# A change to a kernel

A Trainium2 kernel in raw Bass. Each change is traced through the code before it is run; then its result is given, and at the end why.

## The inputs

From the reference program:

~~~python
D_MODEL = 2048
BATCH = 1
SEQ = 512
DEPTH = 1
PLE_DIM = 256
D_CONV = D_MODEL // 2
CONV_K = 3
D_REC = D_MODEL // 2
HG_HEAD_DIM = 128
HG_HEADS = D_REC // HG_HEAD_DIM
HG_VDIM = D_REC // HG_HEADS
CHUNK = 64
EPS = 1e-6
LB_FLOOR = 1e-30
IN_SPLITS = [D_CONV, D_CONV, D_CONV, D_CONV,
             D_REC, D_REC, D_REC, D_REC,
             D_MODEL, D_MODEL]
IN_COLS = sum(IN_SPLITS)
ATTN_WIDTH = D_MODEL // 2
HEAD_DIM_ATTN = 128
N_HEADS_ATTN = ATTN_WIDTH // HEAD_DIM_ATTN
DILATION_PATTERNS = ((128, 1), (512, 4), (2048, 16))
RET_WIDTH = D_MODEL // 2
N_HEADS_RET = 4
RET_V_DIM = RET_WIDTH // N_HEADS_RET
RET_QK_DIM = RET_V_DIM // 2
RET_CHUNK = 128
MIX_WIDTH = ATTN_WIDTH + RET_WIDTH
IN_SPLIT_SIZES = (ATTN_WIDTH, ATTN_WIDTH, ATTN_WIDTH, ATTN_WIDTH,
                  N_HEADS_RET * RET_QK_DIM, N_HEADS_RET * RET_QK_DIM, RET_WIDTH, RET_WIDTH)
IN_PROJ_WIDTH = sum(IN_SPLIT_SIZES)
NORM_EPS = 1e-6
MASK_VALUE = -1e30
_drawn_inputs = setup_inputs
def setup_inputs(seed=0):
    out = dict(first_inputs(seed))
    for name, value in second_inputs(seed + 1).items():
        if name != "x":
            out[name + "_2"] = value
    return out
def setup_inputs(seed=0):
    import zlib
    import numpy as np
    out = dict(_drawn_inputs(seed))
    spreads = {}
    factors = {'norm_mix_g': 3.964,
     'hg_norm_g': 8.0,
     'ple_norm_g': 8.0,
     'final_norm_g': 2.703,
     'norm_gain_2': 8.0,
     'b_ada_2': 3.572,
     'final_gain_2': 2.844}
    for name, (base, spread) in spreads.items():
        noise = np.random.default_rng([zlib.crc32(name.encode()), seed]).standard_normal(out[name].shape)
        drawn = base * np.exp(spread * noise) if base else spread * noise
        out[name] = __import__('jax').numpy.asarray(drawn.astype(out[name].dtype))
    for name, factor in factors.items():
        out[name] = (out[name] * factor).astype(out[name].dtype)
    return out
~~~

## The kernel

This version passes the check below. Parts that the changes do not touch are left out, as marked.

~~~python
from collections import deque
import numpy as np
import concourse.bass as bass
from concourse import mybir
F32 = mybir.dt.float32
F32R = mybir.dt.float32r
F16 = mybir.dt.float16
U16 = mybir.dt.uint16
ALU = mybir.AluOpType
ACT = mybir.ActivationFunctionType
S = 512
D = 2048
EPS = 1e-6
# ... lines 14 to 24 left out
for _n, _w in [("mix_g", 16), ("conv", 24), ("lb", 8), ("hg_g", 8), ("ple_g", 16), ("fin_g", 16),
# ... lines 26 to 29 left out
class Signal:
    def __init__(self, nc, name, by=1):
        self.sem, self.by, self.n, self.at = nc.alloc_semaphore(name), by, 0, {}
    def step(self, *events):
        self.n += self.by
        for e in events:
            assert e not in self.at, e
            self.at[e] = self.n
        return self.by
# ... lines 39 to 41 left out
    def wait_ge(self, signal, value):
        if self.met.get(signal, 0) < value:
            self.e.wait_ge(signal.sem, value)
            self.met[signal] = value
# ... lines 46 to 150 left out
HALF = [slice(0, 256), slice(256, 512)]
# ... lines 152 to 162 left out
def build(nc, xT, pT, vec, logits, cst, masks, ident, w_in, w_a, w_b, w_o, w_gate, w_proj,
# ... lines 164 to 166 left out
    T, A, V, G, Y = (Engine(e) for e in (nc.tensor, nc.scalar, nc.vector, nc.gpsimd, nc.sync))
    base = 16512
    def sb(name, shape, dt, at):
        return nc.alloc_sbuf_tensor_at(name, [128] + shape, dt, offset=base + at)
    RAW = sb("RAW", [NRAW, 2, 512], F32, 0)
    WH = sb("WH", [NSPL, 2, 512], F32R, 16384)
    WL = sb("WL", [NSPL, 2, 512], F32R, 28672)
# ... lines 174 to 180 stand in the diff
    MOD = sb("MOD", [48], F32, C0 + 3072 + 4 * NVEC)
    SM = sb("SM", [96], F32, C0 + 3264 + 4 * NVEC)
    LOGI = sb("LOGI", [8], F32, C0 + 3648 + 4 * NVEC)
    W0 = C0 + 3680 + 4 * NVEC
    def vcol(name, j):
        a, w = VEC[name]
        assert j < w
        return VV[:, a + j:a + j + 1]
# ... lines 189 to 191 left out
    bank = [nc.alloc_psum_tensor(f"bank{i}", [128, 512], F32) for i in range(8)]
    dense = Signal(nc, "dense_matmuls")
    side = Signal(nc, "side_matmuls")
# ... lines 195 to 213 left out
    def take(n, low, high):
        got = [b for b in age if shared[0] or low <= b < high][:n]
# ... lines 216 to 219 left out
    def special_bank(key, by, event):
        b = take(1, NDENSE, 8)[0]
        banks[key] = b
        was, held[b] = held[b], (by, event)
        return bank[b], was
# ... lines 225 to 227 left out
    def pe_dense(name, xh, xl, ready, swap=False, kmap=None, fed=False, cols=slice(0, 512)):
# ... lines 229 to 234 left out
        for k in range(nk):
# ... lines 236 to 243 left out
            for q, i, parts in work:
# ... lines 245 to 253 left out
                for j in parts:
# ... lines 255 to 265 left out
                    ins = nc.tensor.matmul(bank[b][:, cols], l, r[:, cols], start=first, stop=final)
                    done = [(name, i)] * (j == 2 and q == nk - 1)
                    done += [("unit", n)] * (j == 2 and k % 2 == 1 and (q, i) == work[-1][:2])
                    if done:
                        ins.then_inc(dense.sem, dense.step(*done))
# ... lines 271 to 274 left out
    def act_dense(name, feed=None, ahead=2):
        for k in range(NK[name]):
            n = FIRST[name] + k // 2
            while made["hi"] < hi_upto(n, k):
                m = made["hi"]
                made["hi"] += 1
                if m == 0:
                    yield from feed.upto(1)
                    A.wait_ge(ld["w0"], (yield ld["w0"], 0))
                    nc.scalar.copy(WH[:, 0, 0], RAW[:, 0, 0]).then_inc(hi.sem, hi.step("first"))
                    A.wait_ge(raw[0], (yield raw[0], 0))
                    nc.scalar.copy(WH[:, 0, 1], RAW[:, 0, 1]).then_inc(hi.sem, hi.step(0))
# ... lines 287 to 290 left out
                nc.scalar.copy(WH[:, m % NSPL], RAW[:, m % NRAW]).then_inc(hi.sem, hi.step(m))
# ... lines 292 to 296 left out
    def dve_dense(name, feed=None, ahead=2):
        for k in range(NK[name]):
            n = FIRST[name] + k // 2
            while made["lo"] < lo_upto(n, k):
                m = made["lo"]
                made["lo"] += 1
                if m == 0:
                    yield from feed.upto(1)
                    for k2, event in ((0, "first"), (1, 0)):
                        V.wait_ge(hi, (yield hi, event))
                        nc.vector.tensor_tensor(WL[:, 0, k2], RAW[:, 0, k2], WH[:, 0, k2].bitcast(F32), ALU.subtract
                                                ).then_inc(lo.sem, lo.step(event))
# ... lines 309 to 312 left out
                nc.vector.tensor_tensor(WL[:, m % NSPL], RAW[:, m % NRAW], WH[:, m % NSPL].bitcast(F32),
                                        ALU.subtract).then_inc(lo.sem, lo.step(m))
# ... lines 315 to 328 left out
    def sp_dense(name):
        for k in range(NK[name]):
            n = FIRST[name] + k // 2
            while made["load"] < load_upto(n, k):
# ... lines 333 to 341 stand in the diff
        nc.scalar.activation(y, m, ACT.Ln).then_inc(act.sem, act.step((key, "ln")))
        A.wait_ge(act, (yield act, (key, "ln")))
        nc.scalar.activation(y, y, ACT.Exp, scale=-0.5).then_inc(act.sem, act.step((key, "y")))
    def rsqrt_dve(key, scale, m, y, t, eps=EPS):
        V.wait_ge(side, (yield side, (key, "sum")))
        nc.vector.tensor_scalar(m, bank[banks[key]][:, :], scale, eps, ALU.mult, ALU.add
# ... lines 348 to 360 left out
    SC = sb("SC", [5, 512], F32, 73728 + 11 * 2048)
# ... lines 362 to 370 left out
    VN = sb("VN", [4, 512], F32, W0 + 24576)
    O = sb("O", [8, 512], F32, W0 + 32768)
    YA = sb("YA", [8, 512], F32, W0 + 49152)
    CGB = sb("CGB", [4, 514], F32, W0 + 65536)
# ... lines 375 to 380 stand in the diff
    CH = [slice(128 * c, 128 * c + 128) for c in range(4)]
    def feed_raw_act():
        A.wait_ge(ld["vec"], (yield ld["vec"], 0))
        for k in range(16):
            A.wait_ge(xload[k], (yield xload[k], 0))
            nc.scalar.activation(XH1[:, k], X0[:, k], ACT.Copy, scale=vcol("mix_g", k)
                                 ).then_inc(xhi.sem, xhi.step(("raw", k)))
            for j in range(max(k - 2, 0) if k < 11 else k - 1, 16 if k == 15 else k if k > 9 else k - 1):
                if j > 4:
                    A.wait_ge(dve, (yield dve, ("acc0", j - 4)))
                nc.scalar.activation(SC[:, SQ_AT[j % 4] if j else 2], X0[:, j], ACT.Square
# ... lines 392 to 401 left out
    def feed_raw_dve():
        V.wait_ge(ld["vec"], (yield ld["vec"], 0))
        for k in range(16):
            V.wait_ge(xhi, (yield xhi, ("raw", k)))
            nc.vector.scalar_tensor_tensor(
                out=XL1[:, k], in0=X0[:, k], scalar=vcol("mix_g", k), in1=XH1[:, k].bitcast(F32),
                op0=ALU.mult, op1=ALU.subtract).then_inc(xlo.sem, xlo.step(("raw", k)))
            for j in range(k - 2, 16 if k == 15 else k - 1):
                if j > 0:
# ... lines 411 to 413 left out
                    nc.vector.tensor_tensor(SC[:, 2], SC[:, 2], SC[:, SQ_AT[j % 4]], ALU.add
                                            ).then_inc(dve.sem, dve.step(("acc0", j)))
            yield
    def feed_h_act():
        for k in range(16):
            A.wait_ge(dve, (yield dve, ("nrm", k)))
            nc.scalar.activation(XH[:, k], X0[:, k], ACT.Copy, scale=vcol("mix_g", k)
                                 ).then_inc(xhi.sem, xhi.step(("h", k)))
            yield
    def feed_h_dve():
        for k in range(17):
# ... lines 425 to 430 left out
            if k > 0:
                V.wait_ge(xhi, (yield xhi, ("h", k - 1)))
                nc.vector.scalar_tensor_tensor(
                    out=XL[:, k - 1], in0=X0[:, k - 1], scalar=vcol("mix_g", k - 1),
                    in1=XH[:, k - 1].bitcast(F32), op0=ALU.mult, op1=ALU.subtract
# ... lines 436 to 454 left out
    def norm0_pe():
# ... lines 456 to 459 left out
        T.wait_ge(dve, (yield dve, "ones"))
        ones_sum(b, SC[:, 2], ("r0", "sum"))
# ... lines 462 to 469 left out
    def bound_dve():
        V.wait_ge(ld["vec"], (yield ld["vec"], 0))
        nc.vector.tensor_tensor(T8, vall("lb"), vall("lb"), ALU.subtract).then_inc(dve.sem, dve.step("lb0"))
# ... lines 473 to 477 left out
        nc.vector.tensor_tensor(LBV, T8, T8, ALU.subtract).then_inc(dve.sem, dve.step("lb3"))
# ... lines 479 to 490 left out
    FU = [EE[:, 0], EE[:, 1], XX[:, 0], XX[:, 1]]
# ... lines 492 to 547 left out
    def forget_dve(half):
# ... lines 549 to 555 left out
        for i in range(4):
            V.wait_ge(dense, (yield dense, (("fl", half), i)))
            src = bank[banks["fl", half][i]][:, :]
            if half:
                nc.vector.tensor_copy(LF[:, i], src).then_inc(ev_d.sem, ev_d.step((("fl", half), i)))
            else:
                nc.vector.tensor_tensor(LF[:, i], src, R0[:, :], ALU.mult
# ... lines 563 to 572 left out
        for i in range(4):
            V.wait_ge(act, (yield act, ("f_ln", half, i)))
            nc.vector.scalar_tensor_tensor(out=FT[i], in0=LF[:, i], scalar=0.0, in1=FT[i], op0=ALU.min,
                                           op1=ALU.subtract).then_inc(dve.sem, dve.step(("f_ls", half, i)))
# ... lines 577 to 590 left out
    def hgrn_pe(i, hh):
# ... lines 592 to 599 left out
        def diagonal():
# ... lines 601 to 603 left out
            for n in range(8):
                y = 64 * (n % 2)
                t = slice(64 * n, 64 * n + 64)
                ins = nc.tensor.matmul(b[y:y + 64, t], kk[:, t], q[:, t], start=True, stop=True, tile_position=(0, y))
            ins.then_inc(side.sem, side.step(("prod", hh, 0)))
        def within_halves(lev):
# ... lines 610 to 612 left out
            for n in range(8):
                y = 64 * (n % 2)
                t = XX[:, lev % 3, 64 * n:64 * n + 64]
                ins = nc.tensor.matmul(b[y:y + 64, 32 * n:32 * n + 32].rearrange("p (n x) -> p n x", x=h), t,
                                       late(t, lev), start=True, stop=True, tile_position=(0, y))
            ins.then_inc(side.sem, side.step(("prod", hh, lev)))
        def across_halves():
            b = yield from product_bank(7)
            T.wait_ge(dve, (yield dve, ("xl", hh, 7)))
            for c in range(4):
                ins = nc.tensor.matmul(b[0:64, 64 * c:64 * c + 64], XX[:, 1, 128 * c:128 * c + 64],
                                       XX[:, 1, 128 * c + 64:128 * c + 128], start=True, stop=True,
                                       tile_position=(0, 0))
            ins.then_inc(side.sem, side.step(("prod", hh, 7)))
        def across_chunks():
# ... lines 628 to 631 left out
            nc.tensor.matmul(b[:, CH[1]], XX[:, 2, CH[2]], XX[:, 2, CH[3]], start=True, stop=True
                             ).then_inc(side.sem, side.step(("prod", hh, 8)))
# ... lines 634 to 636 left out
            nc.tensor.matmul(b[:, end], XX[:, 0, CH[1]], XX[:, 0, end], start=True, stop=True
                             ).then_inc(side.sem, side.step(("prod", hh, 9)))
# ... lines 639 to 657 left out
        b2, was = special_bank(("hn", hh), dve, (("hn", hh), "m"))
# ... lines 659 to 663 left out
        for c in range(4):
            ins = nc.tensor.matmul(b[:, 128 * c:512], VN[:, c, 128 * i:128 * i + 128], AT[:, 640 * c:512 * c + 512],
                                   start=c == 0, stop=c == 3)
# ... lines 667 to 674 stand in the diff
        half = hh // 4
        lf, r = LF[:, i], RR[:, :]
        def take(lev):
            A.wait_ge(side, (yield side, ("prod", hh, lev)))
            b = bank[banks["prod", hh, lev]]
            if hh:
                A.wait_ge(side, (yield side, ("av", hh - 1)))
            else:
                A.wait_ge(pool, (yield pool, "at0"))
            if lev == 8:
                nc.scalar.copy(AT[:, 128:256], b[:, 0:128]).then_inc(act.sem, act.step())
                nc.scalar.copy(AT[:, 1408:1536], b[:, 128:256]).then_inc(act.sem, act.step(("take", hh, 8)))
            else:
                av = AT[:, 0:1024].rearrange("p (c t) -> p c t", c=2)[:, :, 256:512]
                nc.scalar.copy(av, b[:, :].rearrange("p (c t) -> p c t", c=2)
                               ).then_inc(act.sem, act.step(("take", hh, 9)))
        for lev in range(1, 10):
            h = 1 << (lev - 1)
            E = EE[:, lev % 2]
# ... lines 694 to 704 left out
            elif lev == 1:
                A.wait_ge(dve, (yield dve, (("hn", hh - 1), "r")))
            else:
                A.wait_ge(side, (yield side, (("hn", hh - 1), "sum")))
# ... lines 709 to 714 left out
            nc.scalar.activation(vw(E)[:, :, :h], vw(r)[:, :, :h], ACT.Exp
                                 ).then_inc(act.sem, act.step(("low", hh, lev)))
# ... lines 717 to 719 left out
        yield from take(9)
        yield
# ... lines 722 to 727 stand in the diff
        yield
    def hgrn_dve(i, hh):
        half = hh // 4
        lf, kk, q, r = LF[:, i], KK[:, i], Q[:, i], RR[:, :]
        def take(lev):
            b = bank[banks["prod", hh, lev]]
            if lev == 0:
                at, src = ATD, b[:, :].rearrange("p (c t) -> p c t", c=4)
                msk = MASK[:, 0].unsqueeze(1).broadcast_to([128, 4, 128])
                V.wait_ge(ld["msk"], (yield ld["msk"], 0))
                if hh:
                    V.wait_ge(side, (yield side, ("av", hh - 1)))
                else:
                    V.wait_ge(pool, (yield pool, "at0"))
            else:
                h = 1 << (lev - 1)
                at = ATD.rearrange("p c (n x) -> p c n x", x=2 * h)[:, :, :, h:]
                src = b[:, 0:256].rearrange("p (c n x) -> p c n x", c=4, x=h)
                msk = late(MASK[:, lev], lev).unsqueeze(1).broadcast_to([128, 4, 64 // h, h])
                V.wait_ge(dve, (yield dve, ("take", hh, lev - 1)))
            V.wait_ge(side, (yield side, ("prod", hh, lev)))
            nc.vector.copy_predicated(at, msk, src).then_inc(dve.sem, dve.step(("take", hh, lev)))
        for lev in range(1, 10):
            h, u = 1 << (lev - 1), lev % 2
            E, X = EE[:, u], XX[:, lev % 3]
# ... lines 753 to 757 left out
            if lev > 3:
                V.wait_ge(side, (yield side, ("prod", hh, lev - 3)))
# ... lines 760 to 763 left out
            V.wait_ge(act, (yield act, ("low", hh, lev)))
# ... lines 765 to 778 left out
                yield from take(lev - 3)
                yield from take(lev - 2)
            yield
# ... lines 782 to 787 stand in the diff
        nc.vector.scalar_tensor_tensor(
            out=O[:, hh], in0=bank[banks["av", hh]][:, :], scalar=vcol("hg_g", hh), in1=XX[:, 1],
            op0=ALU.mult, op1=ALU.mult).then_inc(dve.sem, dve.step(("o", hh)))
# ... lines 791 to 798 left out
    SGT = sb("SGT", [512], F32, C0 + 1024)
    def conv_dve(half):
        for i in range(4):
            j = 4 * half + i
            V.wait_ge(ev_d, (yield ev_d, (("xa", half), i)))
            nc.vector.tensor_scalar(YA[:, j], CGB[:, i, 0:512], vcol("conv", j), None, ALU.mult
                                    ).then_inc(dve.sem, dve.step(("conv0", j)))
            V.wait_ge(dve, (yield dve, ("conv0", j)))
            nc.vector.scalar_tensor_tensor(out=YA[:, j], in0=CGB[:, i, 1:513], scalar=vcol("conv", 8 + j),
# ... lines 808 to 811 left out
            nc.vector.scalar_tensor_tensor(out=YA[:, j], in0=CGB[:, i, 2:514], scalar=vcol("conv", 16 + j),
# ... lines 813 to 816 left out
    def silu_act(name, tmp):
        for i in range(4):
# ... lines 819 to 824 left out
            nc.scalar.activation(TMP[:, i % 2], bank[banks[name][i]][:, :], ACT.Sigmoid
                                 ).then_inc(act.sem, act.step(("silu", name, i)))
    def silu_dve(name, dst, ready):
        for i in range(4):
            V.wait_ge(act, (yield act, ("silu", name, i)))
            nc.vector.tensor_tensor(TMP[:, i % 2], TMP[:, i % 2], bank[banks[name][i]][:, :], ALU.mult
# ... lines 831 to 836 left out
    def split_act(tag, dst, src, made_by, gone=None):
        for k in range(len(made_by)):
# ... lines 839 to 841 left out
            nc.scalar.copy(dst[:, k], src[:, k]).then_inc(xhi.sem, xhi.step((tag, k)))
            yield
    def split_dve(tag, dst, src, high, n):
        for k in range(n):
            V.wait_ge(xhi, (yield xhi, (tag, k)))
            nc.vector.tensor_tensor(dst[:, k], src[:, k], high[:, k].bitcast(F32), ALU.subtract
# ... lines 848 to 912 left out
    XT = sb("XT", [16, 512], F32, W0 + 49152)
    X1 = sb("X1", [16, 512], F32, W0)
    PH = sb("PH", [2, 512], F32R, W0 + 32768)
# ... lines 916 to 921 stand in the diff
    WG = sb("WG", [5, 128], F32, W0 + 49152)
    R1, R12 = NN[:, 1], NN[:, 3]
    GG = SM[:, 64:80]
# ... lines 925 to 930 left out
    def feed_g_act():
        for k in range(16):
            A.wait_ge(dve, (yield dve, ("gn", k)))
            A.wait_ge(dense, (yield dense, (("wo", 3), 3)))
            nc.scalar.activation(XH[:, k], GT[:, k % 4], ACT.Copy, scale=vcol("ple_g", k)
                                 ).then_inc(xhi.sem, xhi.step(("g", k)))
            yield
    def feed_g_dve():
        for k in range(17):
            if k < 16:
                V.wait_ge(dve, (yield dve, ("r_ple", "r")))
                if k < 4:
                    V.wait_ge(side, (yield side, ("r_ple", "sum")))
# ... lines 944 to 948 left out
            if k > 0:
                V.wait_ge(xhi, (yield xhi, ("g", k - 1)))
                nc.vector.scalar_tensor_tensor(
                    out=XL[:, k - 1], in0=GT[:, (k - 1) % 4], scalar=vcol("ple_g", k - 1),
                    in1=XH[:, k - 1].bitcast(F32), op0=ALU.mult, op1=ALU.subtract
# ... lines 954 to 963 left out
    def feed_h2_dve():
        for k in range(17):
# ... lines 966 to 977 left out
            if k > 0:
                V.wait_ge(xhi, (yield xhi, ("h2", k - 1)))
                nc.vector.scalar_tensor_tensor(
                    out=XL[:, k - 1], in0=GT[:, (k - 1) % 4], scalar=MOD[:, k - 1:k],
                    in1=XH[:, k - 1].bitcast(F32), op0=ALU.add, op1=ALU.subtract
# ... lines 983 to 990 left out
    def spill_dve():
        V.wait_ge(dve, (yield dve, ("r_1", "r")))
        V.wait_ge(pool, (yield pool, ("acc2", 11)))
        for k in range(16):
            V.wait_ge(dve, (yield dve, ("h2n", min(k + 1, 15))))
            nc.vector.scalar_tensor_tensor(out=X1[:, k], in0=X1[:, k], scalar=vcol("fin_g", k), in1=R1,
# ... lines 997 to 1011 left out
    PT = sb("PT", [4, 512], F32, W0 + 65536)
    PP = sb("PP", [2, 512], F32, W0 + 73728)
    TB = sb("TB", [TOEP], F32, W0 + 77824)
    TN = sb("TN", [4, 512], F32, W0 + 81408)
    CT = sb("CT", [2, TOEP], F16, W0 + 89600)
# ... lines 1017 to 1022 stand in the diff
        for c in range(4):
            if c == 0:
# ... lines 1025 to 1029 left out
            nc.tensor.matmul(b[:, :], YY[:, 9 + 2 * r, 128 * c:128 * c + 128], YY[:, 8 + 2 * r],
                             start=True, stop=True).then_inc(side.sem, side.step(("rs", r, c)))
            yield
        for u in range(2):
# ... lines 1034 to 1039 left out
            for c in range(4):
                ins = nc.tensor.matmul(b[:, :], V2[:, c, 256 * r + 128 * u:256 * r + 128 * u + 128], PT[:, c],
                                       start=c == 0, stop=c == 3)
                if c == 3:
                    ins.then_inc(side.sem, side.step(("rv", r, u)))
            yield
# ... lines 1046 to 1053 stand in the diff
    def retention_act(r, left):
        A.wait_ge(ld["cst"], (yield ld["cst"], 0))
        A.wait_ge(dve, (yield dve, "lg"))
# ... lines 1057 to 1066 left out
        for u in range(2):
            A.wait_ge(side, (yield side, ("rv", r, u)))
            nc.scalar.copy(YY[:, 8 + 2 * r + u], bank[banks["rv", r, u]][:, :]
                           ).then_inc(act.sem, act.step(("ry", r, u)))
            A.wait_ge(act, (yield act, ("ry", r, u)))
            A.wait_ge(dve, (yield dve, ("rtb", r)))
            nc.scalar.activation(TN[:, u], YY[:, 8 + 2 * r + u], ACT.Square
# ... lines 1074 to 1079 stand in the diff
        yield
    def retention_dve(r, left):
        V.wait_ge(act, (yield act, ("rex", r)))
# ... lines 1083 to 1088 left out
        for c in range(4):
            yield
            V.wait_ge(side, (yield side, ("rs", r, c)))
            V.wait_ge(dve, (yield dve, ("rtb", r)))
            if r:
                V.wait_ge(side, (yield side, ("rv", r - 1, 1)))
            nc.vector.tensor_tensor(PT[:, c], bank[banks["rs", r, c]][:, :],
                                    TB[:, 384 - 128 * c:896 - 128 * c], ALU.mult
                                    ).then_inc(dve.sem, dve.step(("rp", r, c)))
        yield
        yield
# ... lines 1100 to 1105 stand in the diff
        V.wait_ge(dve, (yield dve, (("rn", r), "r")))
        for u in range(2):
            nc.vector.tensor_tensor(YY[:, 8 + 2 * r + u], YY[:, 8 + 2 * r + u], TN[:, 3], ALU.mult
# ... lines 1109 to 1112 left out
    def attention_pe(h, K, Vt, left):
        half, j = h // 4, h % 4
        def scores(i):
# ... lines 1116 to 1119 left out
            nc.tensor.matmul(b[:, :], YY[:, h, 128 * i:128 * i + 128], K[:, j], start=True, stop=True
                             ).then_inc(side.sem, side.step(("as", h, i)))
# ... lines 1122 to 1124 left out
        for i in range(4):
# ... lines 1126 to 1132 left out
            for c in range(4):
                ins = nc.tensor.transpose(b[:, 128 * c:128 * c + 128], PP[:, i % 2, 128 * c:128 * c + 128],
                                          IDN[:, :])
                if c == 3:
                    ins.then_inc(side.sem, side.step(("at", h, i)))
# ... lines 1138 to 1143 left out
        for c in range(4):
            ins = nc.tensor.matmul(b[:, :], Vt[:, c, 128 * j:128 * j + 128], PT[:, c], start=c == 0, stop=c == 3)
            if c == 3:
                ins.then_inc(side.sem, side.step(("ao", h)))
# ... lines 1148 to 1150 left out
    def attention_act(h, left):
# ... lines 1152 to 1160 left out
        for i in range(4):
# ... lines 1162 to 1166 left out
            A.wait_ge(side, (yield side, ("at", h, i)))
            if h:
                A.wait_ge(side, (yield side, ("ao", h - 1)))
            else:
                A.wait_ge(side, (yield side, ("rv", 3, 1)))
            nc.scalar.copy(PT[:, :, 128 * i:128 * i + 128],
                           bank[banks["at", h, i]][:, :].rearrange("p (c t) -> p c t", c=4)
# ... lines 1174 to 1178 left out
        A.wait_ge(side, (yield side, ("ao", h)))
        nc.scalar.copy(YY[:, h], bank[banks["av", 8 + h]][:, :]).then_inc(act.sem, act.step(("ay", h)))
        left.discard(h)
        yield
    def attention_dve(h, left):
        sl = -float(2.0 ** -(h + 1))
        def soft(i):
            P, st = PP[:, i % 2], SS[:, 4 * (i % 2):4 * (i % 2) + 4]
            V.wait_ge(side, (yield side, ("as", h, i)))
            V.wait_ge(dve, (yield dve, ("atb", h)))
            if i > 1:
                V.wait_ge(side, (yield side, ("at", h, i - 2)))
            elif h:
                V.wait_ge(side, (yield side, ("at", h - 1, i + 2)))
            nc.vector.tensor_tensor_reduce(P, bank[banks["as", h, i]][:, :], TB[:, 384 - 128 * i:896 - 128 * i],
# ... lines 1194 to 1230 left out
    A2 = sb("A2", [512], F32, W0 + 73728)
    G2 = sb("G2", [4, 512], F32, W0 + 75776)
# ... lines 1233 to 1245 left out
    def feed_y_act():
        for k in KORDER:
            A.wait_ge(dve, (yield dve, ("gated", k)))
            A.wait_ge(dense, (yield dense, ("unit", FIRST["z", 4] + k // 2)))
            nc.scalar.copy(XH[:, k], YY[:, k]).then_inc(xhi.sem, xhi.step(("y", k)))
            yield
    def feed_y_dve():
        for k in KORDER:
            V.wait_ge(xhi, (yield xhi, ("y", k)))
            nc.vector.tensor_tensor(XL[:, k], YY[:, k], XH[:, k].bitcast(F32), ALU.subtract
# ... lines 1256 to 1258 left out
    def pe():
        shared[0] = True
# ... lines 1261 to 1267 stand in the diff
        for half in range(2):
            if half:
# ... lines 1270 to 1296 left out
            yield from pe_dense(("wo", g), XH, XL, "m", fed=g == 0)
        for g in range(4):
            yield from pe_dense(("proj", g), PH, PL, "p")
# ... lines 1300 to 1307 stand in the diff
        b1, was1 = special_bank("r_1", dve, ("r_1", "m"))
        b2, was2 = special_bank("r_12", dve, ("r_12", "m"))
        T.wait_ge(was2[0], (yield was2))
        T.wait_ge(pool, (yield pool, ("acc2", 11)))
        T.wait_ge(dve, (yield dve, "wg"))
        ones_sum(b2, AC[:, 1], None, stop=False)
        nc.tensor.matmul(b2[:, :], WG[:, 4], AC[:, 0], start=False, stop=False)
        for i in range(4):
            T.wait_ge(act, (yield act, ("sq2", 12 + i)))
            ins = nc.tensor.matmul(b2[:, :], WG[:, i], SQ2[:, 2 + i], start=False, stop=i == 3)
            if i == 3:
                ins.then_inc(side.sem, side.step(("r_12", "sum")))
        T.wait_ge(was1[0], (yield was1))
        ones_sum(b1, AC[:, 0], None, stop=False)
        for i in range(4):
            ones_sum(b1, SQ2[:, 2 + i], ("r_1", "sum") if i == 3 else None, start=False, stop=i == 3)
# ... lines 1324 to 1353 left out
        yield from pe_dense(("out", 3), XH, XL, "y", kmap=KORDER, fed=True, cols=HALF[0])
        turns.specials.append(idle(2))
        turns.specials.append(out_norm_pe(0))
        yield from pe_dense(("out", 4), XH, XL, "y", kmap=KORDER, fed=True, cols=HALF[1])
        yield from out_norm_pe(1)
    def out_norm_pe(h):
# ... lines 1360 to 1369 stand in the diff
        turns = act_turns
        A.use(LNEXP)
        nc.scalar.dma_start(VV[:, :], vec).then_inc(ld["vec"].sem, ld["vec"].step(0))
        turns.specials.append(start_part("act", bound_act(), rsqrt_act("r0", SC[:, 3], R0[:, :])))
        yield from act_dense(("fl", 0), raw_feed["act"], 1)
        yield from turns.finish(turns.specials)
        for half in range(2):
# ... lines 1377 to 1384 left out
            for i in range(4):
# ... lines 1386 to 1391 left out
                nc.scalar.activation(Q[:, i], bank[banks["q", half][i]][:, :], ACT.Sigmoid
                                     ).then_inc(act.sem, act.step(("qsig", half, i)))
            yield from act_dense(("iv", half))
            for i in range(4):
                A.wait_ge(dense, (yield dense, (("iv", half), i)))
                nc.scalar.copy(VN[:, i], bank[banks["iv", half][i]][:, :]
# ... lines 1398 to 1401 left out
            for i in range(4):
                A.wait_ge(dense, (yield dense, (("cg", half), i)))
                A.wait_ge(dve, (yield dve, ("lf", half, 3)))
                nc.scalar.copy(CGB[:, i, 2:], bank[banks["cg", half][i]][:, :]
# ... lines 1406 to 1416 left out
        for g in range(4):
# ... lines 1418 to 1421 left out
            for i in range(4):
# ... lines 1423 to 1425 left out
                nc.scalar.activation(M[:, 4 * g + i], bank[banks["ga", g][i]][:, :], ACT.Sigmoid
# ... lines 1427 to 1429 left out
        for g in range(4):
# ... lines 1431 to 1433 left out
            for i in range(4):
# ... lines 1435 to 1440 left out
                nc.scalar.activation(SG[:, i], bank[banks["gb", g][i]][:, :], ACT.Sigmoid
# ... lines 1442 to 1449 left out
        for g in range(4):
            yield from act_dense(("wo", g), None if g else m_feed)
            if g == 0:
# ... lines 1453 to 1455 left out
                for k in range(2):
                    nc.scalar.copy(PH[:, k], PR[:, k]).then_inc(xhi.sem, xhi.step(("p", k)))
            for i in range(4):
                j = 4 * g + i
                A.wait_ge(ev_d, (yield ev_d, (("wo", g), i)))
                if j == 0:
                    dst = AC[:, 0]
                    A.wait_ge(xlo, (yield xlo, ("o", 7)))
                else:
                    dst = GT[:, i]
                    if j > 4:
                        A.wait_ge(pool, (yield pool, ("acc1", j - 4)))
                    else:
                        A.wait_ge(dve, (yield dve, ("m", 15)))
# ... lines 1470 to 1475 stand in the diff
                A.wait_ge(ev_d, (yield ev_d, (("wo", 3), 3)))
                nc.scalar.copy(XT[:, j], bank[banks["proj", g][i]][:, :]
                               ).then_inc(ev_a.sem, ev_a.step((("proj", g), i)))
            if g == 0:
                yield from rsqrt_act("r_ple", NN[:, 0], NN[:, 1])
                turns.specials.append(rows_of(g_feed["act"], 16))
        for g in range(4):
            yield from act_dense(("gate", g), g_feed["act"])
            for i in range(4):
# ... lines 1485 to 1490 left out
                nc.scalar.activation(GT[:, i], bank[banks["gate", g][i]][:, :], ACT.Sigmoid
# ... lines 1492 to 1504 left out
        A.wait_ge(side, (yield side, ("r_1", "sum")))
        A.wait_ge(xlo, (yield xlo, ("h2", 15)))
        for i in range(4):
            A.wait_ge(dense, (yield dense, (("qr", 0), i)))
            nc.scalar.copy(YY[:, 8 + 2 * i], bank[banks["qr", 0][i]][:, :]
# ... lines 1510 to 1513 left out
        for i in range(4):
            A.wait_ge(dense, (yield dense, (("kr", 0), i)))
            nc.scalar.activation(YY[:, 9 + 2 * i], bank[banks["kr", 0][i]][:, :], ACT.Copy, scale=SCALE
# ... lines 1517 to 1524 left out
        for half in range(2):
            yield from act_dense(("vr", half))
            A.wait_ge(spilled, (yield spilled, 15))
            for i in range(4):
                A.wait_ge(dense, (yield dense, (("vr", half), i)))
                nc.scalar.copy(V2[:, i, 512 * half:512 * half + 512], bank[banks["vr", half][i]][:, :]
# ... lines 1531 to 1535 left out
        for half in range(2):
            K, Vt = (KB, VB) if half else (KA0, VA0)
            yield from act_dense(("qa", half))
            for i in range(4):
                A.wait_ge(dense, (yield dense, (("qa", half), i)))
                nc.scalar.activation(YY[:, 4 * half + i], bank[banks["qa", half][i]][:, :], ACT.Copy, scale=SCALE
# ... lines 1542 to 1544 left out
            for name, dst in (("ka", K), ("va", Vt)):
                yield from act_dense((name, half))
                if half:
                    A.wait_ge(side, (yield side, ("rv", 3, 1)))
                for i in range(4):
                    A.wait_ge(dense, (yield dense, ((name, half), i)))
                    nc.scalar.copy(dst[:, i], bank[banks[name, half][i]][:, :]
# ... lines 1552 to 1554 left out
        for zb in ZBASE:
# ... lines 1556 to 1565 left out
            for i in range(4):
# ... lines 1567 to 1570 left out
                nc.scalar.activation(TZ[:, i], bank[banks["z", zb][i]][:, :], ACT.Sigmoid
# ... lines 1572 to 1574 left out
        for g in range(3):
            yield from act_dense(("out", g), y_feed["act"])
            if g == 0:
                A.wait_ge(side, (yield side, ("ao", 7)))
                A.wait_ge(dve, (yield dve, ("gated", 7)))
            for i in range(4):
# ... lines 1581 to 1584 left out
                nc.scalar.activation(G2[:, i] if j else A2[:, :], X3[:, j], ACT.Square
                                     ).then_inc(act.sem, act.step(("sq3", j)))
                A.wait_ge(act, (yield act, ("sq3", j)))
                nc.scalar.activation(X3[:, j], X3[:, j], ACT.Copy, scale=vcol("fg2", j)
                                     ).then_inc(act.sem, act.step(("x4", j)))
        for h in range(2):
            yield from act_dense(("out", 3 + h), y_feed["act"])
            A.use(LNEXP)
            for i in range(4):
# ... lines 1594 to 1596 left out
                nc.scalar.activation(G2[:, i, HALF[h]], X3[:, 12 + i, HALF[h]], ACT.Square
# ... lines 1598 to 1602 left out
    def squares_act(g):
        for j in range(4 * g, 4 * g + 4):
            A.wait_ge(dve, (yield dve, ("x2", j)))
            for u in range(2):
                scale = vcol("fin_g", j) if u else 1.0
                if j == 0:
                    A.wait_ge(side, (yield side, ("r_ple", "sum")))
                    dst = AC[:, u]
# ... lines 1611 to 1619 left out
    def out_norm_act(h):
# ... lines 1621 to 1623 left out
        nc.scalar.activation(N2[:, 1, HALF[h]], N2[:, 0, HALF[h]], ACT.Ln
                             ).then_inc(act.sem, act.step(("r_out", h, "ln")))
        A.wait_ge(act, (yield act, ("r_out", h, "ln")))
        nc.scalar.activation(N2[:, 1, HALF[h]], N2[:, 1, HALF[h]], ACT.Exp, scale=-0.5
                             ).then_inc(act.sem, act.step(("r_out", h, "y")))
    def out_norm_dve(h):
        m, y, t = (N2[:, i, HALF[h]] for i in range(3))
        if h == 0:
            yield from idle(4)
        V.wait_ge(side, (yield side, ("r_out", h, "sum")))
        nc.vector.tensor_scalar(m, bank[banks["r_out", h]][:, HALF[h]], 1.0 / D, EPS, ALU.mult, ALU.add
# ... lines 1635 to 1646 left out
        for k in range(0, 12, 2):
            for i in range(2):
                V.wait_ge(act, (yield act, ("x4", k + i)))
            nc.vector.tensor_tensor(X3[:, k:k + 2, HALF[h]], X3[:, k:k + 2, HALF[h]],
# ... lines 1651 to 1653 left out
        for k in range(12, 16):
            V.wait_ge(act, (yield act, ("sq3", k, h)))
            nc.vector.scalar_tensor_tensor(
                out=X3[:, k, HALF[h]], in0=X3[:, k, HALF[h]], scalar=vcol("fg2", k), in1=y, op0=ALU.mult,
# ... lines 1658 to 1660 left out
    def out_sp(h):
        if h == 0:
            yield from idle(7)
        for k in range(0, 16, 2):
            last = k + (k >= 12)
            Y.wait_ge(dve, (yield dve, ("out", last, h)))
            nc.sync.dma_start(ov[:, k:k + 2, HALF[h]], X3[:, k:k + 2, HALF[h]]
# ... lines 1668 to 1672 left out
    def first_norm_dve():
        yield from idle(4)
        V.wait_ge(dve, (yield dve, ("r_12", "r")))
# ... lines 1676 to 1685 stand in the diff
                                    ).then_inc(dve.sem, dve.step(*(["wg"] if i == 3 else [])))
# ... lines 1687 to 1693 stand in the diff
        yield from turns.finish(turns.specials)
        for half in range(2):
# ... lines 1696 to 1703 left out
            for i in range(4):
                V.wait_ge(act, (yield act, ("qsig", half, i)))
                nc.vector.tensor_tensor(Q[:, i], bank[banks["q", half][i]][:, :], Q[:, i], ALU.mult
# ... lines 1707 to 1712 left out
            for i in range(4):
                V.wait_ge(dense, (yield dense, (("xa", half), i)))
                V.wait_ge(ev_a, (yield ev_a, (("cg", half), i)))
                nc.vector.tensor_tensor(CGB[:, i, 2:], CGB[:, i, 2:], bank[banks["xa", half][i]][:, :], ALU.mult
# ... lines 1717 to 1722 left out
            for i in range(4):
# ... lines 1724 to 1726 left out
                nc.vector.tensor_tensor(YA[:, j], YA[:, j], bank[banks["bg", half][i]][:, :], ALU.mult
# ... lines 1728 to 1737 left out
        for g in range(4):
# ... lines 1739 to 1743 left out
            for i in range(4):
                V.wait_ge(dense, (yield dense, (("wa", g), i)))
                V.wait_ge(ev_a, (yield ev_a, (("ga", g), i)))
                nc.vector.tensor_tensor(M[:, 4 * g + i], M[:, 4 * g + i], bank[banks["wa", g][i]][:, :], ALU.mult
                                        ).then_inc(ev_d.sem, ev_d.step((("wa", g), i)))
        o_feed = Feed(split_dve("o", YL, O, YH, 8))
        for g in range(4):
# ... lines 1751 to 1759 left out
            for i in range(4):
# ... lines 1761 to 1763 left out
                nc.vector.tensor_tensor(SG[:, i], SG[:, i], bank[banks["wb", g][i]][:, :], ALU.mult
# ... lines 1765 to 1769 left out
        for g in range(4):
            yield from dve_dense(("wo", g), None if g else m_feed)
            if g == 0:
                for k in range(2):
                    V.wait_ge(xhi, (yield xhi, ("p", k)))
                    nc.vector.tensor_tensor(PL[:, k], PR[:, k], PH[:, k].bitcast(F32), ALU.subtract
                                            ).then_inc(xlo.sem, xlo.step(("p", k)))
            for i in range(4):
# ... lines 1778 to 1780 left out
                nc.vector.tensor_tensor(X1[:, j], XT[:, j], bank[banks["wo", g][i]][:, :], ALU.add
                                        ).then_inc(ev_d.sem, ev_d.step((("wo", g), i)))
# ... lines 1783 to 1788 stand in the diff
        nc.vector.tensor_scalar(GG, MOD[:, 16:32], 1.0, None, ALU.add).then_inc(dve.sem, dve.step("gg0"))
        V.wait_ge(dve, (yield dve, "gg0"))
        nc.vector.tensor_tensor(GG, GG, vall("ng"), ALU.mult).then_inc(dve.sem, dve.step("gg"))
        V.wait_ge(dve, (yield dve, "gg"))
        nc.vector.tensor_tensor(GF, GG, vall("fin_g"), ALU.mult).then_inc(dve.sem, dve.step("gf"))
# ... lines 1794 to 1808 left out
        yield from rsqrt_dve("r_12", 1.0 / D, NN[:, 0], R12, NN[:, 2], eps=EPS * EPS)
# ... lines 1810 to 1815 left out
        nc.vector.scalar_tensor_tensor(out=LG, in0=LOGI[:, :], scalar=0.0, in1=L8, op0=ALU.min, op1=ALU.subtract
# ... lines 1817 to 1831 left out
        for zb in ZBASE:
# ... lines 1833 to 1841 left out
            for i in range(4):
# ... lines 1843 to 1845 left out
                nc.vector.tensor_tensor(YY[:, k], YY[:, k], bank[banks["z", zb][i]][:, :], ALU.mult
# ... lines 1847 to 1850 left out
        for g in range(5):
            yield from dve_dense(("out", g), y_feed["dve"])
            c = HALF[g - 3] if g > 2 else slice(0, 512)
            for i in range(4):
# ... lines 1855 to 1857 left out
                nc.vector.scalar_tensor_tensor(
                    out=X3[:, j, c], in0=bank[banks["out", g][i]][:, c], scalar=MOD[:, 32 + j:33 + j],
# ... lines 1860 to 1864 left out
    def pool_program():
# ... lines 1866 to 1868 left out
        for hh in range(8):
            if hh:
                G.wait_ge(act, (yield act, ("low", hh - 1, 9)))
            nc.gpsimd.memset(RR[:, :], 0.0).then_inc(pool.sem, pool.step(("r", hh)))
        for j in range(1, 16):
            G.wait_ge(act, (yield act, ("sq1", j)))
            if j > 1:
                G.wait_ge(pool, (yield pool, ("acc1", j - 1)))
            nc.gpsimd.tensor_tensor(AC[:, 0], AC[:, 0], GT[:, j % 4], ALU.add
                                    ).then_inc(pool.sem, pool.step(("acc1", j)))
        for j in range(1, 12):
            for u in range(2):
# ... lines 1881 to 1883 left out
                nc.gpsimd.tensor_tensor(AC[:, u], AC[:, u], SQ2[:, u], ALU.add
# ... lines 1885 to 1892 left out
        for j in range(1, 12):
# ... lines 1894 to 1896 left out
            nc.gpsimd.tensor_tensor(A2[:, :], A2[:, :], G2[:, j % 4], ALU.add
                                    ).then_inc(pool.sem, pool.step(("acc3", j)))
    def sp():
# ... lines 1900 to 1961 left out
        Y.wait_ge(side, (yield side, ("ao", 7)))
# ... lines 1963 to 2014 left out
~~~

## The check

Each version is built for the chip and then run in the instruction-level simulator with its race detector on. The run must end, and the outputs must be finite and agree with the reference within bounds. A version can fail by a data race, a semaphore race, a deadlock, NaN or inf, wrong values, a read of memory that it has not written, or a refusal by the build. The simulator fills memory that was never written with NaN and refuses most reads of bytes that still belong to an earlier tile.

## Change 1, to the kernel above

~~~diff
--- before.py
+++ after.py
@@ -174,7 +174,9 @@
     XH = sb("XH", [16, 512], F32R, 40960)
     XL = sb("XL", [16, 512], F32R, 73728)
     C0 = 106496
-    ONES = sb("ONES", [128], F32, C0)
+    ONES_R = sb("ONES_R", [128], F32R, C0)
+    ONES = ONES_R[:, :].bitcast(F32)
+    ONE0 = sb("ONE0", [128], F32, 73728 + 10 * 2048)
     IDN = sb("IDN", [128], F32, C0 + 512)
     MASK = sb("MASK", [8, 128], U16, C0 + 1024)
     VV = sb("V", [NVEC], F32, C0 + 3072)
@@ -333,9 +335,13 @@
                 yield from load_unit()
             yield from sp_turns.after_step()
     def ones_sum(out, src, event=None, start=True, stop=True):
-        ins = nc.tensor.matmul(out[:, :], ONES[:, :], src, start=start, stop=stop)
+        ins = nc.tensor.matmul(out[:, :], ONES, src, start=start, stop=stop)
         if event:
             ins.then_inc(side.sem, side.step(event))
+    def ones_sum2(out, high, low, event):
+        nc.tensor.matmul(out[:, :], ONES_R[:, :], high, start=True, stop=False)
+        nc.tensor.matmul(out[:, :], ONES_R[:, :], low, start=False, stop=True
+                         ).then_inc(side.sem, side.step(event))
     def rsqrt_act(key, m, y):
         A.use(LNEXP)
         A.wait_ge(dve, (yield dve, (key, "m")))
@@ -375,6 +381,8 @@
     RR = sb("RR", [512], F32, W0 + 73760)
     EE = sb("EE", [2, 512], F32, W0 + 75808)
     XX = sb("XX", [3, 512], F32, W0 + 79904)
+    EL = sb("EL", [512], F32R, W0 + 75808)
+    EH = sb("EH", [512], F32R, W0 + 79904 + 4096)
     AT = sb("AT", [2560], F32, W0 + 86048)
     TMP = sb("TMP", [2, 512], F32, W0 + 94240)
     ATD = AT[:, :].rearrange("p (c x) -> p c x", x=640)[:, :, 0:128]
@@ -667,8 +675,10 @@
             if c == 3:
                 ins.then_inc(side.sem, side.step(("av", hh)))
         yield
-        T.wait_ge(act, (yield act, ("osq", hh)))
-        ones_sum(b2, EE[:, 0], (("hn", hh), "sum"))
+        yield
+        T.wait_ge(act, (yield act, ("osh", hh)))
+        T.wait_ge(dve, (yield dve, ("osl", hh)))
+        ones_sum2(b2, EH[:, :], EL[:, :], (("hn", hh), "sum"))
         yield
         yield
     def hgrn_act(i, hh):
@@ -722,6 +732,9 @@
         A.wait_ge(side, (yield side, ("av", hh)))
         nc.scalar.activation(EE[:, 0], bank[banks["av", hh]][:, :], ACT.Square
                              ).then_inc(act.sem, act.step(("osq", hh)))
+        A.wait_ge(act, (yield act, ("osq", hh)))
+        nc.scalar.copy(EH[:, :], EE[:, 0]).then_inc(act.sem, act.step(("osh", hh)))
+        yield
         yield
         yield
         yield from rsqrt_act(("hn", hh), XX[:, 0], XX[:, 1])
@@ -782,6 +795,10 @@
         yield
         yield
         yield
+        V.wait_ge(act, (yield act, ("osh", hh)))
+        nc.vector.tensor_tensor(EL[:, :], EE[:, 0], EH[:, :].bitcast(F32), ALU.subtract
+                                ).then_inc(dve.sem, dve.step(("osl", hh)))
+        yield
         yield
         yield from rsqrt_dve(("hn", hh), 1.0 / 128, XX[:, 0], XX[:, 1], EE[:, 1])
         V.wait_ge(dve, (yield dve, (("hn", hh), "r")))
@@ -916,6 +933,7 @@
     PL = sb("PL", [2, 512], F32R, W0 + 36864)
     PR = sb("PR", [2, 512], F32, W0 + 40960)
     AC = sb("AC", [2, 512], F32, W0 + 45056)
+    AQ = sb("AQ", [2, 512], F32R, W0 + 45056)
     GT = sb("GT", [4, 512], F32, W0 + 81920)
     NN = sb("NN", [4, 512], F32, W0 + 90112)
     SQ2 = sb("SQ2", [6, 512], F32, W0 + 32768)
@@ -1017,6 +1035,7 @@
     CM = sb("CM", [3, TOEP], F16, W0 + 93184)
     LG = SM[:, 80:88]
     L8 = SM[:, 88:96]
+    TQ = sb("TQ", [2, 512], F32R, W0 + 81408)
     SS = sb("SS", [8], F32, W0 + 98560)
     TP = TN[:, 0:2].rearrange("p a b -> p (a b)")[:, 0:TOEP]
     def retention_pe(r, left):
@@ -1046,8 +1065,9 @@
         yield
         b, was = special_bank(("rn", r), dve, (("rn", r), "m"))
         T.wait_ge(was[0], (yield was))
-        T.wait_ge(dve, (yield dve, ("rsqs", r)))
-        ones_sum(b, TN[:, 0], (("rn", r), "sum"))
+        T.wait_ge(act, (yield act, ("rsqh", r)))
+        T.wait_ge(dve, (yield dve, ("rsql", r)))
+        ones_sum2(b, TQ[:, 1], TQ[:, 0], (("rn", r), "sum"))
         yield
         left.discard(r)
         yield
@@ -1074,6 +1094,8 @@
                                  ).then_inc(act.sem, act.step(("rsq", r, u)))
             yield
         yield
+        A.wait_ge(dve, (yield dve, ("rsqs", r)))
+        nc.scalar.copy(TQ[:, 1], TN[:, 0]).then_inc(act.sem, act.step(("rsqh", r)))
         yield
         yield from rsqrt_act(("rn", r), TN[:, 2], TN[:, 3])
         left.discard(r)
@@ -1100,6 +1122,9 @@
         for u in range(2):
             V.wait_ge(act, (yield act, ("rsq", r, u)))
         nc.vector.tensor_tensor(TN[:, 0], TN[:, 0], TN[:, 1], ALU.add).then_inc(dve.sem, dve.step(("rsqs", r)))
+        V.wait_ge(act, (yield act, ("rsqh", r)))
+        nc.vector.tensor_tensor(TQ[:, 0], TN[:, 0], TQ[:, 1].bitcast(F32), ALU.subtract
+                                ).then_inc(dve.sem, dve.step(("rsql", r)))
         yield
         yield
         yield from rsqrt_dve(("rn", r), 1.0 / 256, TN[:, 2], TN[:, 3], TN[:, 0])
@@ -1261,7 +1286,7 @@
         turns = pe_turns
         T.wait_ge(dve, (yield dve, "ones"))
         for n in range(11):
-            nc.tensor.matmul(bank[7][:, 0:128], ONES[:, :], ONES[:, :], start=True, stop=True)
+            nc.tensor.matmul(bank[7][:, 0:128], ONES, ONES, start=True, stop=True)
         turns.specials.append(start_part("pe", None, norm0_pe()))
         yield from pe_dense(("fl", 0), XH1, XL1, "raw", fed=True)
         yield from turns.finish(turns.specials)
@@ -1300,8 +1325,9 @@
             if g == 0:
                 b, was = special_bank("r_ple", dve, ("r_ple", "m"))
                 T.wait_ge(was[0], (yield was))
-                T.wait_ge(pool, (yield pool, ("acc1", 15)))
-                ones_sum(b, AC[:, 0], ("r_ple", "sum"))
+                T.wait_ge(act, (yield act, "plh"))
+                T.wait_ge(dve, (yield dve, "pll"))
+                ones_sum2(b, AQ[:, 1], AQ[:, 0], ("r_ple", "sum"))
                 turns.specials.append(idle(16))
         for g in range(4):
             yield from pe_dense(("gate", g), XH, XL, "g", fed=True)
@@ -1360,10 +1386,10 @@
         b, was = special_bank(("r_out", h), dve, ("r_out", h, "m"))
         T.wait_ge(was[0], (yield was))
         T.wait_ge(pool, (yield pool, ("acc3", 11)))
-        nc.tensor.matmul(b[:, HALF[h]], ONES[:, :], A2[:, HALF[h]], start=True, stop=False)
+        nc.tensor.matmul(b[:, HALF[h]], ONES, A2[:, HALF[h]], start=True, stop=False)
         for i in range(4):
             T.wait_ge(act, (yield act, ("sq3", 12 + i, h)))
-            ins = nc.tensor.matmul(b[:, HALF[h]], ONES[:, :], G2[:, i, HALF[h]], start=False, stop=i == 3)
+            ins = nc.tensor.matmul(b[:, HALF[h]], ONES, G2[:, i, HALF[h]], start=False, stop=i == 3)
             if i == 3:
                 ins.then_inc(side.sem, side.step(("r_out", h, "sum")))
     def act_program():
@@ -1470,6 +1496,9 @@
                 nc.scalar.activation(dst, X1[:, j], ACT.Square).then_inc(act.sem, act.step(("sq1", j)))
         for g in range(4):
             yield from act_dense(("proj", g))
+            if g == 0:
+                A.wait_ge(pool, (yield pool, ("acc1", 15)))
+                nc.scalar.copy(AQ[:, 1], AC[:, 0]).then_inc(act.sem, act.step("plh"))
             for i in range(4):
                 j = 4 * g + i
                 A.wait_ge(dense, (yield dense, (("proj", g), i)))
@@ -1676,10 +1705,10 @@
         yield from rsqrt_dve("r_1", 1.0 / D, NN[:, 0], R1, NN[:, 2])
     def last_weights_dve():
         yield from idle(4)
-        nc.vector.tensor_scalar(WG[:, 4], ONES[:, :], EPS, None, ALU.mult
+        nc.vector.tensor_scalar(WG[:, 4], ONES, EPS, None, ALU.mult
                                 ).then_inc(dve.sem, dve.step())
         for i in range(4):
-            nc.vector.tensor_scalar(WG[:, i], ONES[:, :], vcol("fin_g", 12 + i), vcol("fin_g", 12 + i),
+            nc.vector.tensor_scalar(WG[:, i], ONES, vcol("fin_g", 12 + i), vcol("fin_g", 12 + i),
                                     ALU.mult, ALU.mult).then_inc(dve.sem, dve.step(("wg", i)))
             V.wait_ge(dve, (yield dve, ("wg", i)))
             nc.vector.tensor_scalar(WG[:, i], WG[:, i], EPS, None, ALU.add
@@ -1687,7 +1716,9 @@
             yield
     def dve_program():
         turns = dve_turns
-        nc.vector.memset(ONES[:, :], 1.0).then_inc(dve.sem, dve.step("ones"))
+        nc.vector.memset(ONE0[:, :], 1.0).then_inc(dve.sem, dve.step("ones0"))
+        V.wait_ge(dve, (yield dve, "ones0"))
+        nc.vector.tensor_copy(ONES_R[:, :], ONE0[:, :]).then_inc(dve.sem, dve.step("ones"))
         turns.specials.append(start_part("dve", bound_dve(),
                                          rsqrt_dve("r0", 1.0 / D, SC[:, 3], R0[:, :], SC[:, 4])))
         yield from dve_dense(("fl", 0), raw_feed["dve"], 1)
@@ -1783,6 +1814,9 @@
         for g in range(4):
             yield from dve_dense(("proj", g))
             if g == 0:
+                V.wait_ge(act, (yield act, "plh"))
+                nc.vector.tensor_tensor(AQ[:, 0], AC[:, 0], AQ[:, 1].bitcast(F32), ALU.subtract
+                                        ).then_inc(dve.sem, dve.step("pll"))
                 yield from rsqrt_dve("r_ple", 1.0 / D, NN[:, 0], NN[:, 1], NN[:, 2])
                 turns.specials.append(rows_of(g_feed["dve"], 16))
         V.wait_ge(dve, (yield dve, "mod"))
~~~

### Trace

1. Hunks in order.
- `ONES` becomes a bitcast view of `ONES_R` (F32R, C0, 512 B); `ONE0` is new at 73728+20480.
- `ones_sum` takes the view; `ones_sum2` issues two F32R matmuls with one `side` step.
- `EL` lies at W0+75808, `EH` at W0+84000.
- hgrn PE/ACT/DVE: events `osh` and `osl`, one extra yield each.
- `AQ` lies over `AC`, `TQ` over `TN[:, 0:2]`.
- retention PE/ACT/DVE: `rsqh`, `rsql`.
- Warm-up, `out_norm_pe` and `last_weights_dve` use the new `ONES`.
- `r_ple`: `plh`, `pll` replace PE's wait on `("acc1", 15)`.
- The DVE start becomes a memset of `ONE0`, then a copy into `ONES_R`.

2. Start of the program. DVE writes `ONE0`, steps `"ones0"`, waits for it, copies to `ONES_R` and steps `"ones"`. That closes the same-engine read after write, which the Trainium skill (VectorE, the DRAIN section) says program order does not make safe. PE still waits for `"ones"` before its 11 warm-up matmuls. `ONES_R` spans C0 to C0+512, where `IDN` begins. The value 1.0 survives any rounding.

3. Does `ONE0` hit live bytes? It takes 512 B of slot 10 of `XL` (94208 to 94720). `SC` begins at 73728+22528 = 96256, so it is clear of that. `XL[:, 10]` is written by `feed_h_dve`, on the same engine, behind waits on `xhi` that follow much other work. The places of `X0`, `XH1`, `XL1` and the bound temporaries are in lines left out, so a clash with them cannot be judged. No printed tensor with an early writer lies there.

4. Operand legality. `ONES` is an access pattern used as lhsT, as rhs `ONES, ONES`, and as a DVE input of 128 columns, like the passing `WH[...].bitcast(F32)`. In `ones_sum2` both operands are F32R: `ONES_R`, `EH`, `EL`, `TQ`, `AQ` each have a writer whose output is declared F32R (`tensor_copy`, `scalar.copy`, `tensor_tensor`). The form matches the passing `WH`/`WL` split. Outputs are [128,512] fp32, one bank. `start=True` then `start=False` are adjacent on PE with no yield between, so no other group clears the bank's bits.

5. Precision. high = rounded(x), low = rounded(x − high). The residue is small, so its own rounding is far below fp32-level need. ones·high + ones·low restores the sum of squares. Values hold.

6. hgrn bytes. `EE` spans W0+75808 to 79904; `EL` is exactly `EE[:, 0]`. `XX` starts at 79904; +4096 is `XX[:, 2]`, ending at 86048 where `AT` starts. ACT: waits `("av", hh)`, squares into `EE[:, 0]`, waits `osq`, copies to `EH`. Are readers of `XX[:, 2]` finished? Levels 2, 5 and 8 use it; level 8's matmul `XX[:, 2, CH[2]]` precedes av on PE. The Trainium skill (TensorE) says matmuls complete in program order, so the av count covers it. DVE's write of it for level 8 was waited for by that matmul.

7. DVE: waits `osh`, subtracts in place. ACT's read of `EE[:, 0]` for `EH` is covered by `osh`; the DVE input and output are the same addresses with the same walk, and `tensor_tensor` has no split-half 2-port mode. PE waits for both `osh` and `osl`, then sums.

8. Who overwrites next? Take hh=0 to hh=1. `EE[:, 0]` is next written by ACT at level 2, behind `A.wait_ge(side, (yield side, (("hn", hh - 1), "sum")))`. `XX[:, 2]` is next written by DVE at level 2; DVE has passed `V.wait_ge(side, (yield side, (key, "sum")))` in `rsqrt_dve` of head 0. `rsqrt_act` writes `XX[:, 1]` only. `FU` uses `EE[:, 0..1]`, `XX[:, 0..1]`, not slot 2. For hh=7 later owners of W0+84000, such as `GT`, come after `("o", 7)`-type waits; the lines between are left out.

9. hgrn turn order. PE: av, two yields, sum. ACT: squares and copy, three yields, `rsqrt_act`. DVE: osl, two yields, `rsqrt_dve`. Chain: av → osq → osh → osl → sum → m → ln. No engine waits on something issued after its own wait in this chain; the shift is one turn on all three, so dense lead among the engines stays the same after it.

10. Retention bytes. `TN` starts at W0+81408; `TQ[:, 0]`=`TN[:, 0]`, `TQ[:, 1]`=`TN[:, 1]`. DVE adds into `TN[:, 0]` (`rsqs`); ACT waits `rsqs` and copies into `TN[:, 1]`, whose last reader is that add. DVE waits `rsqh` and subtracts in place. The read of `TN[:, 0]` on the same DVE after `rsqs` is covered transitively: `rsqh` follows ACT's wait for `rsqs`. PE waits both. `t=TN[:, 0]` in `rsqrt_dve` is written after the "sum" wait. ACT passes m before any work of r+1, so a fresh `TP` write by it follows the matmul; its own lines are left out.

11. Can the retention ping-pong deadlock with the dense pipeline? Count turns: PE issues rs at 1 to 4, rv at 5 and 6, the sum at 8. DVE yields once, then before each c (2 to 5), then twice, so `rsqs` is at about 7, and it stalls there for `rsqh`. ACT, if rsq(1) is at 6, reaches the copy at 8. ACT moving from turn 6 to 8 advances one unit; with NSPL slots it needs a low part several units back, already issued by DVE, and PE reaches 8 without new specials. ACT's first turns are in left-out lines, so this is likely closed rather than proved.

12. `r_ple`. `AC` spans W0+45056 to 49152, over `O[:, 6..7]`; ACT passed `xlo ("o", 7)` before writing `AC[:, 0]`, so `AQ[:, 1]` (old `O[:, 7]`) is free. ACT waits acc1 15, which PE formerly awaited; PE inherits it through `plh`. DVE subtracts after `plh`. The overwrite `dst = AC[:, u]` waits `("r_ple", "sum")` for u = 0 and 1. Pool's acc2 follows the squares. `PR` (40960 to 45056) and `SQ2` (to 45056) do not meet `AQ`.

13. Order there: ACT and DVE both place the pair right after their dense ("proj", 0); acc1 15 needs only `sq1` 15, issued in the "wo" loop. `pll` precedes `rsqrt_dve`. No cycle.

14. Weighing. Every new buffer is written under an F32R name before PE reads it, and each overwrite is held by a "sum" wait. The riskiest new access is ACT's write to `EH` over `XX[:, 2]`, closed by `A.wait_ge(side, (yield side, ("av", hh)))` and, afterwards, by the "sum" wait in `rsqrt_dve`. Residual risks are a turn-order deadlock in retention and the unseen owners of `ONE0`'s slot. The expected outcome is a pass.

Verdict before the run: it passes the check (chance of passing: 80 in 100).

### Result

The version passed the check. It also gave the right result on a Trainium2 chip.

## Why change 1 passed

A near version failed with a data race:

~~~text
RaceCondition: Single-core race (core 0)
WRITE(SC_65) without proper synchronization with prior op READ(SC_65) which is DVE instruction #2, but this WRITE is only synchronized with DVE instructions through #0.
Prior Instruction I-123 : DVE TensorCopy wait:S[dve_work]>=1 out=[dt.float32r@ONES_R_54_set:[[128, 128], [1, 128]]] in=[dt.float32@SC_65_set+2048:[[2560, 128], [1, 128]]]  update:S[dve_work]++1
Current Instruction I-169 : ACT Activation out=[dt.float32@SC_65_set+2048:[[2560, 128], [1, 512]]] in=[dt.float32@X0_61_set+1536:[[8192, 128], [1, 512]], 0, 1, 0] func=ActivationFunctionType.Square  update:S[act_work]++1
~~~

From that version to this one:

~~~diff
--- before.py
+++ after.py
@@ -177,4 +177,5 @@
     ONES_R = sb("ONES_R", [128], F32R, C0)
     ONES = ONES_R[:, :].bitcast(F32)
+    ONE0 = sb("ONE0", [128], F32, 73728 + 10 * 2048)
     IDN = sb("IDN", [128], F32, C0 + 512)
     MASK = sb("MASK", [8, 128], U16, C0 + 1024)
@@ -1716,7 +1717,7 @@
     def dve_program():
         turns = dve_turns
-        nc.vector.memset(SC[:, 4, 0:128], 1.0).then_inc(dve.sem, dve.step("ones0"))
+        nc.vector.memset(ONE0[:, :], 1.0).then_inc(dve.sem, dve.step("ones0"))
         V.wait_ge(dve, (yield dve, "ones0"))
-        nc.vector.tensor_copy(ONES_R[:, :], SC[:, 4, 0:128]).then_inc(dve.sem, dve.step("ones"))
+        nc.vector.tensor_copy(ONES_R[:, :], ONE0[:, :]).then_inc(dve.sem, dve.step("ones"))
         turns.specials.append(start_part("dve", bound_dve(),
                                          rsqrt_dve("r0", 1.0 / D, SC[:, 3], R0[:, :], SC[:, 4])))
~~~

The easiest place to break was the scratch that holds 1.0 before it is copied into `ONES_R`. `ONE0 = sb("ONE0", [128], F32, 73728 + 10 * 2048)` covers 94208 to 94720, while `SC` begins at 73728 + 11 * 2048 = 96256. The early squares therefore cannot touch it.

The near version used `SC[:, 4, 0:128]`. In the message, I-123 is DVE's TensorCopy reading `SC_65` at element 2048, which is row 4. I-169 is ACT's Square of X0 at element 1536, which is j = 3, writing all 512 columns of that row.

`feed_raw_act` waits for `("acc0", j - 4)` only under `if j > 4`. At j = 3 ACT has waited for loads but for no DVE step. The message says so: the write is synchronized with DVE only through #0, and the read is #2. `"ones0"` orders only DVE's memset before its copy, and `"ones"` is awaited by PE. Neither holds ACT back.

The deciding rule, from the message, is that a write needs a wait covering the earlier read by another engine. The same Squares stand in this version; the separate bytes protect the copy. The printed later writers of this slot, of which `feed_h_dve` is the first, run on DVE after the copy and behind waits that cover it. The placement of `X0`, `XH1` and `XL1` is left out, but the pass shows no clash there. The near version on a chip: not run.

The trace in hindsight. Step 3 decided it: it places `ONE0` below `SC`, though it never names ACT's unguarded Squares as the danger, and the weighing puts `EH` first.

Step 13 is false in "acc1 15 needs only `sq1` 15": Pool also waits for `("acc1", j - 1)`, here `("acc1", 14)`, and reaches this loop after its `("low", 6, 9)` wait. All of these precede, so no cycle follows.

Step 14 overstates in "each overwrite is held by a "sum" wait": the slot of `ONE0` is overwritten by `feed_h_dve` on DVE behind other waits, and `ONE0` itself is F32 and never read by PE.

Steps 6, 8, 10, 11 and 12 rested partly on left-out lines, as did the owners of the `ONE0` slot in step 3; step 11's unit counting was a guess. The pass settles the retention deadlock doubt and the `ONE0` clash doubt for this build, and the chip run gave the right result.

To carry over. When a change borrows scratch at the start of a program, list the other engines' first writes to those bytes, including loop trips that a guard such as `if j > 4` exempts from waiting, and check that a wait or separate bytes keep them from the borrower's last read.
